# A change to a kernel

A Trainium2 kernel in Tile. Each change is traced through the code before it is run; then its result is given, and at the end why.

## The inputs

From the reference program:

~~~python
D_MODEL = 2048
BATCH = 1
SEQ = 256
DEPTH = 1
MLA_HEADS = 8
MLA_Q_RANK = 512
MLA_KV_RANK = 256
MLA_NOPE_DIM = 128
MLA_ROPE_DIM = 64
MLA_QK_DIM = MLA_NOPE_DIM + MLA_ROPE_DIM
MLA_V_DIM = 128
MLA_WIDTH = MLA_HEADS * MLA_V_DIM
ROPE_THETA = 10000.0
Q_BLOCK = 128
NEG_INF = -1e30
GLA_HEADS = 4
GLA_VALUE_DIM = D_MODEL // 2
GLA_KEY_DIM = GLA_VALUE_DIM // 2
GLA_HEAD_K = GLA_KEY_DIM // GLA_HEADS
GLA_HEAD_V = GLA_VALUE_DIM // GLA_HEADS
GLA_GATE_RANK = 16
GLA_GATE_TAU = 16.0
GLA_CHUNK = 64
MIX_WIDTH = MLA_WIDTH + GLA_VALUE_DIM
IN_SPLITS = (MLA_Q_RANK, MLA_KV_RANK, MLA_ROPE_DIM,
             GLA_KEY_DIM, GLA_KEY_DIM, GLA_VALUE_DIM, GLA_GATE_RANK, GLA_VALUE_DIM)
IN_COLS = sum(IN_SPLITS)
D_FF = -(-8 * D_MODEL // (3 * 256)) * 256
N_MOD = 6
RMS_EPS = 1e-6
N_META = 16
HEAD_DIM = 128
FOX_HEADS = 6
FOX_W = FOX_HEADS * HEAD_DIM
DIFF_HEADS = 4
DIFF_QK = 64
DIFF_V = 128
DIFF_W = DIFF_HEADS * DIFF_V
CONV_CH = 768
CONV_WIDTH = 31
D_FF_2 = 5632
O_FQ = 0
def setup_inputs(seed=0):
    out = dict(first_inputs(seed))
    for name, value in second_inputs(seed + 1).items():
        if name != "x":
            out[name + "_2"] = value
    return out
def setup_inputs(seed=0):
    import zlib
    import numpy as np
    out = dict(_drawn_inputs(seed))
    spreads = {}
    factors = {'g_pre_mix': 2.675,
     'g_post_mix': 3.994,
     'g_q': 8.0,
     'g_kv': 5.933,
     'g_gla': 13.775,
     'g_pre_ffn': 4.081,
     'g_post_ffn': 16.978,
     'b_f_2': 48.255,
     'lam_q1_2': 200.0,
     'lam_k1_2': 4.9,
     'lam_q2_2': 33.472,
     'lam_k2_2': 20.035,
     'g_sub_2': 53.874,
     'b_dw_2': 22.354,
     'ln_b_2': 119.866,
     'ln_g_2': 44.708,
     'g_pre_mix_2': 3.128,
     'g_post_mix_2': 12.417,
     'g_pre_ffn_2': 3.314,
     'g_post_ffn_2': 14.428}
    for name, (base, spread) in spreads.items():
        noise = np.random.default_rng([zlib.crc32(name.encode()), seed]).standard_normal(out[name].shape)
        drawn = base * np.exp(spread * noise) if base else spread * noise
        out[name] = __import__('jax').numpy.asarray(drawn.astype(out[name].dtype))
    for name, factor in factors.items():
        out[name] = (out[name] * factor).astype(out[name].dtype)
    return out
~~~

## The kernel

This version passes the check below. Parts that the changes do not touch are left out, as marked.

~~~python
import math
from collections import deque
from contextlib import ExitStack, contextmanager
import numpy as np
import concourse.bacc as bacc
import concourse.bass as bass
import concourse.tile as tile
from concourse import mybir
from concourse.bass_utils import run_bass_kernel_spmd
F32 = mybir.dt.float32
F32R = mybir.dt.float32r
BF16 = mybir.dt.bfloat16
# ... lines 13 to 18 left out
T = 256
D = 2048
KT = 16
NM = 16
# ... lines 23 to 30 stand in the diff
TWO_PI_7 = (6.25, 0.03271484375, 0.000469207763671875, 1.2516975402832031e-06,
            3.958120942115784e-09, 1.0231815394945443e-11, 2.1538326678737072e-14)
TWO_PI_12 = (6.28125, 0.0019350051879882812, 3.019813448190689e-07)
MAGIC = 12582912.0
INV_FREQ = np.array([
# ... lines 36 to 39 left out
], np.uint32).view(np.float32)
COLS = {}
_n = 0
for _name, _w in (
    ("b_ada", 96), ("g_pre_mix", 16), ("g_post_mix", 16), ("g_pre_ffn", 16), ("g_post_ffn", 16),
# ... lines 45 to 51 left out
NCOLS = _n
KC = {n: i * 128 for i, n in enumerate(("ident", "tri", "swap", "dup", "swapdup", "mask"))}
TILES2 = ([("ff", 0)] + [(k, i) for i in range(6) for k in ("ca", "cg")] + [("dv", i) for i in range(4)]
# ... lines 55 to 61 stand in the diff
EARLY1 = list(range(8, 16))
# ... lines 63 to 83 stand in the diff
                d[1] += 1
                if d[1] == len(stages):
                    i += 1
                else:
                    d[2] = t + lags[d[1]]
        due = [d for d in due if d[1] < len(stages)]
        t += 1
        yield
# ... lines 92 to 115 left out
class Sides:
    def __init__(self):
        self.q = deque()
    def add(self, gen):
        self.q.append(gen)
    def pump(self, n=1):
        while n and self.q:
            try:
                next(self.q[0])
                n -= 1
            except StopIteration:
                self.q.popleft()
    def drain(self):
        while self.q:
            self.pump(1)
class Kernel:
    RAW, PIECES = 4, 3
    def __init__(self, nc, tc, ctx, I, out, dbg=None):
        nc = Metered(nc)
        self.nc, self.tc, self.I, self.out, self.dbg = nc, tc, I, out, dbg
# ... lines 136 to 143 left out
        self.raw_pools = {"raw": (pool("raw", self.RAW), self.RAW)}
        self.n = 0
        self.items, self.next_dma, self.next_item = [], 0, 0
        self.used, self.raws, self.cur = {}, {}, None
        self.ready = deque()
        self.deferred = []
        self.yp = None
# ... lines 151 to 156 stand in the diff
    def nm(self, s):
        self.n += 1
        return f"{s}_{self.n}"
    @contextmanager
    def phase(self, h2=0, h1=0, f=False, raw=0, own=None):
        old = {k: getattr(self, k, None) for k in ("p2", "p1", "fp", "pc")}
        with ExitStack() as st:
# ... lines 164 to 172 left out
            if raw:
                self.raw_pools[own or "rawx"] = (pool("rawx", raw), raw)
                self.issue_dma()
            yield
        for k, v in old.items():
            setattr(self, k, v)
        if raw:
# ... lines 180 to 196 left out
    def ps(self, s="ps"):
        return self.pp.tile([128, 512], F32, tag="ps", name=self.nm(s))
    def col(self, name, i=0, n=1):
        o, w = COLS[name]
        return self.cols[:, o + i:o + i + n]
# ... lines 202 to 210 stand in the diff
            _, ap, _, key = self.items[j]
            if key == "raw" and j < self.more_until and "mix1b" in self.raw_pools and self.used[key] == self.RAW:
                key = "mix1b"
# ... lines 214 to 221 left out
            raw = pool.tile([128, 2048], F32, tag="raw", name=self.nm("raw"))
            self.nc.sync.dma_start(raw[:, :n], ap)
            self.raws[j] = (raw, key)
    def split_next(self):
        nc = self.nc
        while self.cur is None:
            if self.next_item == len(self.items):
# ... lines 229 to 231 left out
            kind, ap, info, _ = self.items[j]
            raw, key = self.raws.pop(j)
            if kind == "ada":
# ... lines 235 to 242 stand in the diff
                self.cur = [raw, list(info), 0, key]
        raw, left, o, key = self.cur
        n = left.pop(0)
        hi = self.wp.tile([128, 1024], F32R, tag="whi", name=self.nm("whi"))
        lo = self.wp.tile([128, 1024], F32R, tag="wlo", name=self.nm("wlo"))
        nc.scalar.copy(hi[:, :n], raw[:, o:o + n])
        def low():
            nc.vector.tensor_tensor(out=lo[:, :n], in0=raw[:, o:o + n], in1=hi[:, :n].bitcast(F32),
                                    op=ALU.subtract)
        if self.hold:
            self.held.append(low)
# ... lines 254 to 260 left out
        self.ready.append((hi, lo, n))
        return True
    def fill(self):
        while len(self.ready) < self.PIECES - 1 and self.split_next():
            pass
    def take(self):
        p = self.ready.popleft()
        self.fill()
        self.take_no += 1
# ... lines 270 to 300 stand in the diff
            raw, key = self.raws.pop(self.next_item)
            self.gemv(raw, *info)
            self.next_item += 1
# ... lines 304 to 309 left out
    def gemv(self, raw, v, j):
        c = v * 16 + j
        self.nc.vector.scalar_tensor_tensor(out=raw, in0=raw, scalar=1.0, in1=self.csilu, op0=ALU.mult,
                                            op1=ALU.mult, accum_out=self.ada[:, c:c + 1])
        if v < 2:
# ... lines 315 to 320 stand in the diff
                self.nc.vector.tensor_tensor(out=self.mod2, in0=self.ada[:, 80:96],
                                             in1=self.col("g_post_ffn", 0, 16), op=ALU.mult)
    def ada_bias(self, c, n):
        a = self.ada[:, c:c + n]
        self.nc.vector.tensor_tensor(out=a, in0=a, in1=self.col("b_ada", c, n), op=ALU.add)
    def mm3(self, ps, whi, wlo, xhi, xlo, start, stop, share=False):
        mm = self.nc.tensor.matmul
        mm(ps, whi, xhi, start=start, stop=False, skip_group_check=share)
        mm(ps, whi, xlo, start=False, stop=False, skip_group_check=share)
        mm(ps, wlo, xhi, start=False, stop=stop, skip_group_check=share)
    def split_hi_lo(self, dst, src, W, eng=None):
        self.nc.scalar.copy(dst[:, 0, :W], src)
        self.nc.vector.tensor_tensor(out=dst[:, 1, :W], in0=src, in1=dst[:, 0, :W].bitcast(F32), op=ALU.subtract)
    def rstd_from(self, ps, W, n, eps, out=None):
        nc = self.nc
        r = self.h1([128, W], s="rstd") if out is None else out
        nc.scalar.activation(r, ps, AF.Sqrt, scale=1.0 / n, bias=self.eps[eps])
        nc.vector.reciprocal(r, r)
        return r
    def plan(self):
        I = self.I
        self.prog = []
        rest, base = [], 0
        for c, (k0, k1) in enumerate(CHUNKS):
            slots = 2 * (k1 - k0)
            done = 0
            def share(i):
                nonlocal done
                while done < len(rest) * (i + 1) // slots:
                    done += 1
                    self.put_g2(rest[done - 1])
            for k in range(k0, k1):
                self.items.append(self.ada_item(1, k, "start"))
                share(2 * (k - k0))
# ... lines 355 to 362 stand in the diff
            n = 3 * (k1 - k0) // 2
# ... lines 364 to 370 stand in the diff
        self.add_w(I["w_uv"], (1024, 1024))
        for j in range(4):
# ... lines 373 to 386 stand in the diff
            self.add_w(I["w_out2"][n], (1024, 1024))
        self.ffn_items("2")
    def put_g2(self, it):
# ... lines 390 to 395 stand in the diff
        done = 0
        for i, it in enumerate(self.items[lo:hi]):
            out.append(it)
            want = round(sum(rates[:i + 1]) * len(adas) / sum(rates))
            out += adas[done:want]
            done = want
        self.items[lo:hi] = out
    def setup(self):
        nc, I = self.nc, self.I
        nc.sync.dma_start(self.csilu[0:1, :], I["c"])
        self.x = self.bp.tile([128, KT, L], F32, name="xres", tag="xres")
        self.cols = self.const([128, NCOLS], s="cols")
        nc.scalar.dma_start(self.cols, I["cols"])
        nc.vector.memset(self.c32, 0.0)
        self.ones = self.const([128, 128], s="ones")
        nc.vector.memset(self.ones, 1.0)
# ... lines 412 to 419 left out
        self.ada = self.const([128, 96], s="ada")
        self.cps = [self.ps("c") for _ in range(4)]
        for i, ps in enumerate(self.cps):
            nc.tensor.matmul(ps, self.ones[0:1, :], self.csilu[0:1, i * 512:i * 512 + 512], start=True, stop=True)
    def silu_c(self):
        nc = self.nc
        for i, ps in enumerate(self.cps):
            nc.scalar.activation(self.csilu[:, i * 512:i * 512 + 512], ps, AF.Silu)
        self.cps = None
        nc.scalar.activation(self.c32[:, :, 0], self.col("c", 0, 16), AF.Silu)
# ... lines 430 to 433 left out
    def load_consts(self):
        nc, I = self.nc, self.I
# ... lines 436 to 439 left out
        self.ident, self.tri, self.swap, self.dup, self.swapdup = (
            k("ident"), k("tri"), k("swap"), k("dup"), k("swapdup"))
# ... lines 442 to 446 left out
    def load_late(self):
        nc, I = self.nc, self.I
# ... lines 449 to 497 left out
    def block1(self):
        nc = self.nc
        x, W = self.x, T
        sides = Sides()
        with self.phase(own="mix1"):
# ... lines 503 to 509 left out
            with self.phase(h1=10, raw=4, own="start"):
# ... lines 511 to 518 left out
                for k in range(0, KT, 4):
# ... lines 520 to 523 left out
                    sums.append(t)
                self.silu_c()
                rstd = self.h1([128, W], s="rstd")
                nc.scalar.copy(rstd, self.rstd_cols(sums, W, D, 1e-6))
                self.early = []
                self.group_ready = self.early.append
# ... lines 530 to 532 left out
                def group_ready(k):
                    nc.vector.scalar_tensor_tensor(out=gs[:, k:k + 1], in0=self.ada[:, 16 + k:17 + k], scalar=1.0,
                                                   in1=self.col("g_pre_mix", k), op0=ALU.add, op1=ALU.mult)
                    self.h[k] = self.make_h(x[:, k, NM:L], rstd, gs[:, k:k + 1], W, self.ada[:, k:k + 1])
# ... lines 537 to 541 left out
                for it in self.prog[:self.n_main]:
                    if it == ("g1", 11):
                        self.load_late()
                    self.step(it)
# ... lines 546 to 549 left out
            with self.phase(h2=12, h1=13, own="mix1b", raw=1):
                self.kn = {}
                self.o = [None] * 16
                self.qn, self.qr = {}, {}
                sides.add(self.mla_pre())
                self.kra = self.h1([128, T], s="kra")
                nc.vector.memset(self.kra[64:128, :], 1.0)
                nc.scalar.copy(self.kra[0:80, :], self.g1[3][0:80, :T])
                sides.add(self.gate())
                for it in self.prog[self.n_main:]:
                    self.step(it)
# ... lines 561 to 573 stand in the diff
            k = it[1]
            h = self.h[k]
            for t in range(7):
# ... lines 577 to 580 left out
        _, c, p = it
        k0, k1 = CHUNKS[c]
        g, q = divmod(p, (k1 - k0) // 2)
        if q == 0:
            self.g2 = [self.ps("g2") for _ in range(2)]
        for b in range(2):
            ps = self.g2[b]
            for j in range(2):
                k = k0 + 2 * q + j
                h = self.h[k]
                first, last = k == k0, k == k1 - 1
                if g < 2:
                    for t in range(2):
                        w = slice(j * 512 + (2 * b + t) * 128, j * 512 + (2 * b + t) * 128 + 128)
                        self.mm3(ps[:, t * 256:t * 256 + 256], hi[:, w], lo[:, w], h[:, 0, :T], h[:, 1, :T],
                                 start=(first and t == 0), stop=last, share=True)
                else:
# ... lines 598 to 602 left out
                    mm(ps, h[:, 1, t], hi[:, w], start=False, stop=last)
            if last:
# ... lines 605 to 620 left out
    def make_h(self, xk, rstd, gcol, W, shift=None, heap=False):
# ... lines 622 to 641 left out
    def ntile2(self, outs, hs, W, offs, pump=None, lead=None):
# ... lines 643 to 664 left out
    def mla_pre(self):
        nc = self.nc
        W = T
        tiles = []
# ... lines 669 to 672 left out
        raw = [tiles[i // 2][:, (i % 2) * 256:(i % 2) * 256 + 256] for i in range(6)]
        self.cq, self.ckv = [], []
        res = []
        for lo, hi, nfeat in ((0, 4, 512), (4, 6, 256)):
# ... lines 677 to 683 left out
        for i, (lo, hi, nfeat, sq) in enumerate(res):
# ... lines 685 to 688 left out
        for lo, hi, nfeat, st in res:
# ... lines 690 to 712 left out
    def m_uv(self, sides):
        nc = self.nc
        pss = [[self.ps("vm"), self.ps("vm")], [self.ps("vm"), self.ps("vm")]]
        for k in range(2):
# ... lines 717 to 725 left out
            sides.pump(1)
        self.vm = [[None, None], [None, None]]
        for b in range(2):
            for c in range(2):
                v = self.h2([128, 512], s="vm")
                (nc.scalar.copy if c else nc.vector.tensor_copy)(v, pss[b][c])
                self.vm[b][c] = v
    def m_uq(self, sides, j):
        nc = self.nc
        for n in range(3):
            ps = self.ps("uq")
            for k in range(4):
                i = n * 4 + k
                if i % 6 == 0:
                    hi, lo, _ = self.take()
                c = slice((i % 6) * 128, (i % 6) * 128 + 128)
                self.mm3(ps[:, :T], hi[:, c], lo[:, c], self.cq[k][:, 0, :T], self.cq[k][:, 1, :T],
                         start=(k == 0), stop=(k == 3))
            if n < 2:
                if n == 0:
                    qn = self.hh([128, 2, L], F32, s="qn")
                t = qn[:, n, :T]
                nc.scalar.copy(t, ps[:, :T])
                self.qn[2 * j + n] = qn
            else:
                t = self.h1([128, T], s="q")
                nc.scalar.copy(t, ps[:, :T])
                t1 = self.h1([128, T], s="qc")
                nc.vector.tensor_tensor(out=t1, in0=t, in1=self.cos, op=ALU.mult)
                def fin(t=t, t1=t1):
                    p = self.ps("sw")
                    nc.tensor.matmul(p[:, :T], self.swap, t, start=True, stop=True)
                    nc.vector.tensor_tensor(out=t, in0=p[:, :T], in1=self.sin, op=ALU.mult)
# ... lines 759 to 765 stand in the diff
        nc = self.nc
        p = self.ps("krot")
        nc.tensor.matmul(p[:, 0:T], self.dup[0:64, :], self.kra[0:64, :], start=True, stop=True)
# ... lines 769 to 776 left out
        for b in range(2):
            z = self.ps("z")
            nc.tensor.matmul(z, self.kra[64:81, b * 128:b * 128 + 128], self.wgu[64:81, :], start=True, stop=True)
            zs.append(z)
        self.loga = []
        ts = []
        for b in range(2):
            t = self.h2([128, 512], s="absz")
            nc.scalar.activation(t, zs[b], AF.Abs)
            ts.append(t)
        for b in range(2):
            nc.scalar.activation(ts[b], ts[b], AF.Exp, scale=-1.0)
        for b in range(2):
            nc.scalar.activation(ts[b], ts[b], AF.Ln, bias=1.0)
        for b in range(2):
            nc.vector.scalar_tensor_tensor(out=ts[b], in0=zs[b], scalar=0.0, in1=ts[b], op0=ALU.min,
                                           op1=ALU.subtract)
        self.loga = ts
        yield
    def gla(self):
# ... lines 797 to 802 left out
        S = {}
        def st0(h):
# ... lines 805 to 818 left out
        def st1(h):
# ... lines 820 to 825 left out
        def st2(h):
# ... lines 827 to 843 left out
        def st3(h):
            d = S[h]
            pa, pb = self.ps("ds"), self.ps("ds2")
            outs = [pa[:, 0:256], pb[:, 0:256], pa[:, 256:512]]
# ... lines 848 to 852 left out
            nc.scalar.copy(st[0], outs[0])
# ... lines 854 to 857 left out
        def st4(h):
            d = S.pop(h)
# ... lines 860 to 862 left out
            for b in range(2):
                o = ps[:, b * 256:b * 256 + 256]
                mm(o, d["at"][:, b, :], self.vr[(h // 2) * 2 + b][:, hc], start=True, stop=True, skip_group_check=True)
                for n in ((1,) if b == 0 else (2, 3)):
                    p = slice((n % 2) * 64, (n % 2) * 64 + 64)
                    mm(o[p, :], d["qd"][:, n * 64:n * 64 + 64], d["st"][n - 1], start=False, stop=True,
                       skip_group_check=True)
# ... lines 870 to 874 left out
            nc.scalar.activation(ss, ss, AF.Sqrt, scale=1.0 / 256, bias=self.eps[1e-6])
            nc.vector.reciprocal(ss, ss)
            for b in range(2):
# ... lines 878 to 894 stand in the diff
                for b in range(2):
                    nc.tensor.transpose(ps[:, v * 256 + b * 128:v * 256 + b * 128 + 128],
                                        og[:, b * 256 + v * 128:b * 256 + v * 128 + 128], self.ident)
            for v in range(2):
# ... lines 899 to 905 stand in the diff
        mm = nc.tensor.matmul
        S = {}
        def st0(h):
            ps = self.ps("sc")
            r = slice((h % 2) * 64, (h % 2) * 64 + 64)
            qt, kt = self.qn.pop(h), self.kn.pop(h)
            qn, kn, qr, kr = qt[:, h % 2, :T], kt[:, h % 2, :T], self.qr[h // 2], self.krot
            mm(ps[:, 0:128], qn[:, 0:128], kn[:, 0:128], start=True, stop=False)
            mm(ps[:, 0:128], qr[r, 0:128], kr[r, 0:128], start=False, stop=False)
            mm(ps[:, 0:128], self.identb, self.maskb, start=False, stop=True)
            mm(ps[:, 128:384], qn[:, 128:256], kn, start=True, stop=False)
            mm(ps[:, 128:384], qr[r, 128:256], kr[r, :], start=False, stop=False)
            mm(ps[:, 256:384], self.identb, self.maskb, start=False, stop=True)
# ... lines 919 to 925 stand in the diff
            for i in range(3):
                nc.tensor.transpose(pt[:, i * 128:i * 128 + 128], p[:, i * 128:i * 128 + 128], self.ident)
            t = self.h2([128, 384], s="pT")
            nc.scalar.copy(t, pt[:, 0:384])
            S[h]["pT"] = t
        def st3(h):
            pT = S.pop(h)["pT"]
            ps = self.ps("pv")
            c = slice((h % 4) * 128, (h % 4) * 128 + 128)
            mm(ps[:, 0:256], self.vm[0][h // 4][:, c], pT[:, 0:256], start=True, stop=False)
            mm(ps[:, 128:256], self.vm[1][h // 4][:, c], pT[:, 256:384], start=False, stop=True)
# ... lines 937 to 951 stand in the diff
        for i, (a, b) in enumerate(segs):
            nc.vector.tensor_reduce(out=mx[:, i:i + 1], in_=ps[:, a:b], axis=AX.X, op=ALU.max, negate=True)
        if scale != 1.0:
            nc.vector.tensor_scalar(out=mx[:, 0:n], in0=mx[:, 0:n], scalar1=scale, scalar2=None, op0=ALU.mult)
        p = self.h2([128, 512], s="p")
        l = self.sm([128, 4], s="l")
# ... lines 958 to 964 stand in the diff
    def out_proj_a(self, sides, src, W):
        self.pss = [self.ps("o") for _ in range(4)]
        self.part(src, EARLY1 if W == T else EARLY2, W, True, sides)
        for s in sides:
            s.drain()
    def part(self, src, ks, W, first, sides=()):
        i = 0
        order = [(n, k) for k in ks for n in range(4)] if first else [(n, k) for n in range(4) for k in ks]
        for n, k in order:
# ... lines 974 to 976 left out
            while src[k] is None:
                for sd in sides:
                    sd.pump(1)
# ... lines 980 to 986 left out
            if i % 4 == 0:
                self.flush()
                for sd in sides:
                    sd.pump(1)
# ... lines 991 to 1021 left out
        nc.scalar.activation(f, src, AF.Copy, scale=self.gain(n))
        if n == KT - 2:
            nc.scalar.activation(self.dummy, self.eps[1e-6], AF.Sqrt)
    def rstd_cols(self, terms, W, n, eps):
        nc = self.nc
        mm = nc.tensor.matmul
        spans = [(a, min(128, W - a)) for a in range(0, W, 128)]
        ps = self.ps("sums")
# ... lines 1030 to 1036 left out
        if W % 128:
            parts.append((slice(0, W % 128), slice(full, full + 1)))
        for p, c in parts:
            nc.scalar.activation(r[p, c], ps[p, c], AF.Sqrt, scale=1.0 / n, bias=self.eps[eps][p])
        for p, c in parts:
            nc.vector.reciprocal(r[p, c], r[p, c])
        pr = self.ps("rstd")
        for i, (a, w) in enumerate(spans):
            mm(pr[:, a:a + w], r[0:w, i:i + 1].to_broadcast([w, 128]), self.ident[0:w, 0:w], start=True, stop=True,
               skip_group_check=True)
# ... lines 1047 to 1051 left out
    def release(self, n):
        while n and self.held:
            self.held.pop(0)()
            n -= 1
    def scale_f(self, k, n, W, rstd):
        f = self.f[:, k:k + n, :W]
        self.nc.vector.tensor_tensor(out=f, in0=f, in1=rstd.unsqueeze(1).to_broadcast([128, n, W]), op=ALU.mult)
# ... lines 1059 to 1061 left out
    def residual(self, W, off, stats, gain, shift=None):
        nc = self.nc
        Wx, o = stats
# ... lines 1065 to 1067 left out
        def hi(k):
            self.h[k] = h = self.hh([128, 2, L], s="h")
            nc.scalar.activation(h[:, 0, :Wx], self.x[:, k, o:o + Wx], AF.Copy, scale=gain(k))
        def lo(k):
# ... lines 1072 to 1079 stand in the diff
        self.scale_f(1, 1, W, rstd)
        lo(0)
        self.add_f(1, 1, W, off)
        hi(1)
        self.scale_f(2, 2, W, rstd)
        lo(1)
        self.add_f(2, 2, W, off)
        for k in range(0, KT, 2):
# ... lines 1088 to 1093 stand in the diff
            else:
                self.release(9)
                self.hold = False
# ... lines 1097 to 1099 left out
            for i in (k, k + 1):
                sq = self.h1([128, Wx], s="sq")
                nc.scalar.activation(sq, self.x[:, i, o:o + Wx], AF.Square)
                sqs.append(sq)
# ... lines 1104 to 1109 stand in the diff
        sq, self.r_sum = self.r_sum, None
        if sq is not None:
            W = self.r.shape[1]
            st = self.ps("st2")
            self.nc.tensor.matmul(st[:, :W], self.ones, sq, start=True, stop=True)
# ... lines 1115 to 1123 left out
    def ffn_items(self, pre):
        I = self.I
        for j0, nj in PARTS:
            for j in range(j0, j0 + nj):
                for c in range(2):
                    self.add_w(I[f"gu{pre}"][j, c], (1024, 1024))
            for n in range(KT):
                a = (nj + 1) // 2 * 128
                self.add_w(I[f"down{pre}"][PARTS.index((j0, nj))][n], (a, nj * 128 - a))
    def ffn_core(self, conv, gain, lead):
# ... lines 1134 to 1138 left out
        for pi, (j0, nj) in enumerate(PARTS):
            hid = []
            todo = deque()
            stages = [deque(), deque()]
# ... lines 1143 to 1206 left out
        if self.dbg is not None and name in self.dbg:
# ... lines 1208 to 1211 left out
    def in_proj2(self):
        self.sa, self.sb, self.sc, self.sd = [Sides() for _ in range(4)]
# ... lines 1214 to 1216 left out
        def pump():
            for sd in (self.sc, self.sb, self.sd):
                sd.pump(1)
            while self.sa.q and (self.nc.vector.columns - v0) / 0.96 < (self.nc.tensor.columns - t0) / 2.4 * ALPHA:
                self.sa.pump(1)
# ... lines 1222 to 1269 left out
    def evac2(self, what, ps):
        nc = self.nc
        kind, i = what
# ... lines 1273 to 1290 left out
        elif kind in ("fq", "dq"):
# ... lines 1292 to 1295 left out
        elif kind in ("fk", "dk"):
# ... lines 1297 to 1357 left out
        def add():
            g.tensor_tensor(out=y[2], in0=y[2], in1=product, op=ALU.add)
# ... lines 1360 to 1385 left out
    def conv_norm(self):
# ... lines 1387 to 1408 left out
        nc.tensor.matmul(st[:, :HQ], self.ones, sqs[0], start=True, stop=True)
# ... lines 1410 to 1412 left out
        for i in range(6):
            nc.vector.scalar_tensor_tensor(out=ys[i], in0=ys[i], scalar=self.col("ln_g_2", i), in1=rstd,
                                           op0=ALU.mult, op1=ALU.mult)
        for i in range(6):
            nc.scalar.activation(ys[i], ys[i], AF.Silu, bias=self.col("ln_b_2", i))
        yield
        for i in range(6):
            t = self.ytile()
            self.split_hi_lo(t, ys[i], HQ)
# ... lines 1422 to 1424 left out
    def fox(self):
        nc = self.nc
        mm = nc.tensor.matmul
        S = {}
        self.fhs = self.ps("fhs")
        def st0(h):
            q, k = self.u["fq", h], self.u["fk", h]
            e = self.ident[0:6, h:h + 1]
            ps = self.ps("fs")
            for b, (a, n) in enumerate(((0, 144), (144, 272))):
# ... lines 1435 to 1437 left out
                mm(o, self.cum[0:6, 16 + 128 * b:144 + 128 * b], e.to_broadcast([6, n]), start=False, stop=False)
                mm(o, e.to_broadcast([6, 128]), self.ncum[0:6, 0:n], start=False, stop=False)
# ... lines 1440 to 1442 left out
            mm(o, self.cum[0:6, 14:16], e.to_broadcast([6, 16]), start=False, stop=False)
            mm(o, e.to_broadcast([6, 2]), self.ncum[0:6, 0:16], start=False, stop=False)
            mm(o, self.identb[0:16, 14:16], self.maskb[0:16, 0:16], start=False, stop=True)
# ... lines 1446 to 1459 stand in the diff
        pt, pm = self.ps("pt"), self.ps("pm")
        tr = nc.tensor.transpose
        tr(pt[:, 0:128], p[:, 16:144], self.ident)
        tr(pt[:, 128:256], p[:, 160:288], self.ident)
        tr(pt[:, 256:384], p[:, 288:416], self.ident)
        tr(pm[0:16, 0:128], p[:, 0:16], self.ident)
        tr(pm[0:16, 128:256], p[:, 144:160], self.ident)
        t = self.h2([128, 384], s="pT")
        m = self.h1([128, 256], s="pm")
        nc.scalar.copy(t, pt[:, 0:384])
        nc.vector.tensor_copy(m[0:16, :], pm[0:16, 0:256])
        return t, m
    def fox_pv(self, h, v, pT, pm):
        nc = self.nc
        mm = nc.tensor.matmul
        ps = self.ps("fo")
# ... lines 1476 to 1479 left out
        nc.scalar.copy(t[:, 0, 2:HQ], ps[:, 2:HQ])
        nc.vector.tensor_tensor(out=t[:, 1, 2:HQ], in0=ps[:, 2:HQ], in1=t[:, 0, 2:HQ].bitcast(F32),
                                op=ALU.subtract)
        self.yt[h] = t
    def small_softmax(self, ps, n, scale):
# ... lines 1485 to 1490 left out
        v.tensor_tensor(out=p[0:2], in0=s3, in1=mx[0:2, 0:n].unsqueeze(2).to_broadcast([2, n, 16]),
                        op=ALU.subtract)
        nc.scalar.activation(p[0:2], p[0:2], AF.Exp, scale=scale)
# ... lines 1494 to 1499 left out
        mm = nc.tensor.matmul
# ... lines 1501 to 1522 left out
    def diff(self):
        nc = self.nc
        v = nc.vector
        mm = nc.tensor.matmul
        sc = 64 ** -0.5
        S = {}
        segs = ((0, 144), (144, 416))
        yb = [self.h2([128, 4, 128], s="yd") for _ in range(2)]
        yh = self.h2([128, 4, 128], s="ydh")
        def st0(h):
# ... lines 1533 to 1542 left out
        def st1(h):
# ... lines 1544 to 1560 left out
        def st1b(h):
            soft(h, 1)
# ... lines 1563 to 1572 left out
        def st2(h):
            S[h] = self.p_transpose(S[h])
        def st3(h):
# ... lines 1576 to 1619 left out
        for y, P in ((yb[0], slice(0, 128)), (yb[1], slice(0, 128)), (yh, slice(0, 2))):
# ... lines 1621 to 1644 left out
            v.reciprocal(ss, ss)
            v.tensor_tensor(out=ss, in0=ss, in1=k, op=ALU.mult)
            v.tensor_tensor(out=y[P], in0=y[P], in1=ss.unsqueeze(2).to_broadcast([P.stop, 4, 128]), op=ALU.mult)
# ... lines 1648 to 1650 left out
        for h in range(4):
            ps = self.ps("dT")
            nc.tensor.transpose(ps[:, 0:2], yh[0:2, h], self.ident[0:2, 0:2])
            nc.tensor.transpose(ps[:, 2:130], yb[0][:, h], self.ident)
            nc.tensor.transpose(ps[:, 130:258], yb[1][:, h], self.ident)
            t = self.ytile()
            nc.scalar.activation(t[:, 0, :HQ], ps[:, :HQ], AF.Copy, scale=self.gsub)
            v.scalar_tensor_tensor(out=t[:, 1, :HQ], in0=ps[:, :HQ], scalar=self.gsub, in1=t[:, 0, :HQ].bitcast(F32),
                                   op0=ALU.mult, op1=ALU.subtract)
            self.y[6 + h] = t
            yield
    def run(self):
# ... lines 1663 to 1665 left out
        mod, gf, mod2 = [self.const([128, 16], s="mod") for _ in range(3)]
        self.mod2 = mod2
        at = lambda t, o=0: (lambda k: t[:, o + k:o + k + 1])
        with self.tc.tile_pool(name="csilu", bufs=1) as cs:
            self.csilu = cs.tile([128, D], F32, name="csilu", tag="csilu")
            self.c32 = cs.tile([128, 16, 32], F32, name="c32", tag="c32")
            self.arows = cs.tile([128, 512], F32, name="arows", tag="arows")
# ... lines 1673 to 1675 left out
            with self.phase(f=True):
                with self.phase(h1=12):
                    v.tensor_tensor(out=mod, in0=self.ada[:, 32:48], in1=self.col("g_post_mix", 0, 16), op=ALU.mult)
# ... lines 1679 to 1688 stand in the diff
                    self.dump("ada", self.ada)
                    self.in_proj2_first(self.residual(T, NM, (L, 0), lambda k: self.col("g_pre_mix_2", k)))
                    self.dump("x2", self.x)
        with self.tc.tile_pool(name="y", bufs=15) as self.yp:
            with self.phase(h2=14, h1=26, own="mix2"):
                self.lambda_()
                self.in_proj2()
                self.out_proj_a([self.sc, self.sb, self.sd, self.sa], self.y, HQ)
            g = lambda n: (lambda k: self.col(n, k))
# ... lines 1698 to 1705 left out
def tiles_of(w, k_order=None):
    K, N = w.shape
    t = w.reshape(K // 128, 128, N // 128, 128).transpose(2, 1, 0, 3)
    return t if k_order is None else t[:, :, k_order]
def cols_of(v):
    return v.reshape(-1, 128).T
# ... lines 1712 to 1717 left out
def blocks(b):
    return np.stack(b, 1).reshape(128, len(b) // 16, 2048).transpose(1, 0, 2)
def pair_layout(ts):
    return blocks([t[:, k] for k in range(16) for t in ts])
def ffn_layout(p, gate, up, down):
# ... lines 1723 to 1726 left out
    out = {f"gu{p}": np.concatenate(gu).reshape(FF, 2, 128, 2048)}
    for i, (j0, nj) in enumerate(PARTS):
        out[f"down{p}_{i}"] = d[:, :, j0:j0 + nj].reshape(16, 128, nj * 128)
    return out
def layouts(i):
    f = np.float32
    a = {}
    a["x"] = i["x"][0].T.reshape(16, 128, 256).transpose(1, 0, 2)
    a["meta"] = i["meta_tokens_2"].T.reshape(16, 128, 16).transpose(1, 0, 2)
# ... lines 1736 to 1743 stand in the diff
    g2 = np.concatenate([qg, kg, vg, rg], 1).reshape(16, 128, 6, 512)
    a["w_g2"] = np.concatenate([g2[k0:k1].transpose(2, 0, 1, 3).reshape(-1, 128, 512) for k0, k1 in CHUNKS]
                               ).reshape(24, 4, 128, 512).transpose(0, 2, 1, 3).reshape(24, 128, 2048)
    a["w_uk"] = tiles_of(i["w_uk"][0]).transpose(1, 0, 2, 3).reshape(128, 2048)
    a["w_uv"] = i["w_uv"][0].reshape(2, 128, 1024).transpose(1, 0, 2).reshape(128, 2048)
    uq = i["w_uq"][0].reshape(512, 8, 192)
    uqs = []
    for j in range(4):
        rope = np.concatenate([uq[:, 2 * j, 128:], uq[:, 2 * j + 1, 128:]], 1)
        t = tiles_of(np.concatenate([uq[:, 2 * j, :128], uq[:, 2 * j + 1, :128], rope], 1))
        uqs.append(t.transpose(1, 0, 2, 3).reshape(128, 1536))
    a["w_uq"] = np.stack(uqs)
# ... lines 1756 to 1758 left out
    base = dict(fq=0, fk=768, fv=1536, dq=2310, dk=2822, dv=3334, ca=3846, cg=4614)
    ts = []
    for k, n in TILES2:
        if k == "ff":
            c = w[:, 2304:2310]
            c = np.concatenate([c] * 21 + [c[:, :2]], 1)
        else:
            c = w[:, base[k] + 128 * n:base[k] + 128 * n + 128]
        ts.append(tiles_of(c)[0])
    a["w_in2"] = np.concatenate([pair_layout(ts[:FIRST2])] + [pair_layout(ts[n:n + 2]) for n in range(FIRST2, 43, 2)])
    a["w_out2"] = out_layout(i["w_out_2"][0], EARLY2, LATE2)
    a.update(ffn_layout("2", i["w_gate_2"][0], i["w_up_2"][0], i["w_down_2"][0]))
    cols = np.zeros((128, NCOLS), f)
    def put(name, v):
        o, n = COLS[name]
        cols[:, o:o + n] = v.reshape(128, n)
    for n in ("b_ada", "g_pre_mix", "g_post_mix", "g_pre_ffn", "g_post_ffn", "g_q", "g_kv", "g_pre_mix_2",
              "g_post_mix_2", "g_pre_ffn_2", "g_post_ffn_2", "g_sub_2", "b_dw_2", "ln_g_2", "ln_b_2"):
        put(n, cols_of(i[n][0]))
    put("w_dw_2", i["w_dw_2"][0].reshape(31, 6, 128).transpose(2, 1, 0))
    put("w_ffn_conv_2", i["w_ffn_conv_2"][0].reshape(3, FF, 128).transpose(2, 1, 0))
# ... lines 1780 to 1797 left out
def build(nc, arrays, dbg=None):
    I = {}
    for name, v in arrays.items():
        I[name] = nc.dram_tensor(f"in_{name}", list(v.shape), mybir.dt.from_np(v.dtype), kind="ExternalInput").ap()
# ... lines 1802 to 1815 left out
~~~

## The check

Each version is built for the chip and then run in the instruction-level simulator with its race detector on. The run must end, and the outputs must be finite and agree with the reference within bounds. A version can fail by a data race, a semaphore race, a deadlock, NaN or inf, wrong values, a read of memory that it has not written, or a refusal by the build. The simulator fills memory that was never written with NaN and refuses most reads of bytes that still belong to an earlier tile. Tile gives a tile its slot at its first write; tiles of one tag take their slots in the order in which the code first writes them, while other ready work may be reordered; a deadlock over slots is found when the kernel is built. The race detector takes semaphore waits and drains, with what follows from them, as order. Queue order serves between TensorE's matmuls and transposes, except in the row-tile case below; on another engine it does not order a compute instruction's write after an earlier compute instruction's read, whatever the distance. It also counts as data races, when nothing orders them, two engines on one PSUM bank and 32-partition quadrant, reads included; two matmuls from different row tiles of one tiling mode into one bank and quadrant; and two Pool instructions in which different Q7 cores both read or both write the same 16 partitions, the cores being counted from each operand's start partition. A wait on an engine's compute instruction covers its earlier compute instructions. Most reads of SBUF or PSUM bytes last written under another tensor's name are refused, padding included.

## Change 1, to the kernel above

~~~diff
--- before.py
+++ after.py
@@ -23,8 +23,9 @@
 L = T + NM
 HQ = L - 14
 FF = 44
-PE_ADA = (2, 4)
-ADA_ORDER = [2] * 16 + [4] * 16 + [3] * 16
+QUADS = ((0, 2), (0, 3), (2, 0), (2, 1), (2, 2), (2, 3), (4, 0), (4, 1), (4, 2), (4, 3), (3, 3))
+QUAD_FIRST = [1, 1, 1, 1, 1, 1, 1, 1, 1, 1, 1, 1, 1, 1, 1, 1, 1, 1, 1, 1, 1, 1, 1, 1, 1, 1, 1, 1, 0, 0, 0, 0, 0, 0, 0, 0, 0, 0, 0, 0]
+FFN_ADA = (3, 2, 2, 1)
 CHUNKS = ((0, 2), (2, 6), (6, 10), (10, 16))
 PARTS = ((0, 15), (15, 15), (30, 14))
 NEG = -1.0e30
@@ -55,7 +56,10 @@
           + [(k, i) for i in range(4) for k in ("dq", "dk")] + [("fv", i) for i in range(6)]
           + [(k, i) for i in range(6) for k in ("fq", "fk")])
 MORE = 40
-ADA_RATE = (16, 16, 20, 20, 10)
+ADA_AT = [0, 0, 0, 0, 0, 0, 0, 0, 0, 0, 0, 0, 2, 2, 1, 2, 2, 2, 1, 1, 2, 1, 2, 2, 1, 3, 2, 1, 2, 1, 1, 1, 1, 0, 1, 1, 0, 1, 2, 0, 1, 1]
+FOX_LAGS = (1, 1, 1, 1, 2)
+MLA_LAGS, MLA_EVERY = (2, 1, 1, 2, 2), 2
+GLA_LAGS, GLA_EVERY = (0, 1, 1, 1, 1, 1, 1), 2
 FIRST, FIRST2 = 3, 5
 POOL_TAPS = 12
 ALPHA = 0.75
@@ -63,21 +67,14 @@
 LATE1 = list(range(8))
 EARLY2 = list(range(10, 16)) + list(range(6, 10)) + [0, 1, 2]
 LATE2 = [3, 4, 5]
-def pipe(items, stages, every=1):
-    n = len(items)
-    for t in range((n - 1) * every + len(stages)):
-        for s in reversed(range(len(stages))):
-            i, rest = divmod(t - s, every)
-            if rest == 0 and 0 <= i < n:
-                stages[s](items[i])
-        yield
-def stream(n, ready, stages, lags):
+def stream(n, ready, stages, lags, every=1):
     due = []
-    i = seen = t = 0
+    i = seen = t = free = 0
     while i < n or due:
-        while seen < n and ready(seen):
+        while seen < n and t >= free and ready(seen):
             due.append([seen, 0, t + lags[0]])
             seen += 1
+            free = t + every if every > 1 else t
         for d in due:
             if d[2] <= t:
                 stages[d[1]](d[0])
@@ -151,6 +148,7 @@
         self.left, self.piece = 0, None
         self.hold, self.held = False, []
         self.dma_limit = 1 << 30
+        self.on_quad = {}
         self.pending_ada, self.take_no, self.ada_due = None, 0, 0
         self.r_sum = None
         self.rx = self.const([128, L], s="rx")
@@ -202,9 +200,10 @@
     def add_w(self, ap, pieces, pool="raw"):
         self.items.append(("w", ap, pieces, pool))
     def ada_item(self, v, j, pool="raw"):
-        if v in PE_ADA:
-            return ("rows", self.I["w_ada_rows"][PE_ADA.index(v), j], (v, j), pool)
         return ("ada", self.I["w_ada"][v, j], (v, j), pool)
+    def quad_item(self, n, pool="raw"):
+        v, q = QUADS[n // 4]
+        return ("quad", self.I["w_quad"][n // 4, n % 4], (v, q, n % 4), pool)
     def issue_dma(self):
         while self.next_dma < min(len(self.items), self.dma_limit):
             j = self.next_dma
@@ -235,8 +234,8 @@
                 self.gemv(raw, *info)
                 self.used[key] -= 1
                 self.issue_dma()
-            elif kind == "rows":
-                self.rows(raw, *info)
+            elif kind == "quad":
+                self.quad(raw, *info)
                 self.used[key] -= 1
                 self.issue_dma()
             else:
@@ -270,31 +269,32 @@
         if self.pending_ada and self.take_no >= self.ada_due:
             self.finish_ada()
         return p
-    def rows(self, raw, v, j):
+    def quad(self, raw, v, q, i):
         mm = self.nc.tensor.matmul
-        last = j == (15 if v > 0 else 3)
-        if j == 0:
+        if i == 0:
             self.pa = self.ps("pa")
         for g in range(4):
-            mm(self.pa[32 * g:32 * g + 32, :], self.c32[:, j if v > 0 else 4 * j + g, :],
-               raw[:, 512 * g:512 * g + 512], start=(j == 0), stop=last, skip_group_check=True)
-        if last:
+            mm(self.pa[32 * g:32 * g + 32, :], self.c32[:, 4 * i + g, :], raw[:, 512 * g:512 * g + 512],
+               start=(i == 0), stop=(i == 3), skip_group_check=True)
+        if i == 3:
+            self.finish_ada()
             self.nc.scalar.copy(self.arows, self.pa)
-            def fin(v=v):
+            def fin():
                 ps = self.ps("pa2")
-                n, c = (4, v * 16) if v > 0 else (1, -4 * v)
-                for i in range(4):
-                    mm(ps[:, i:4 * n:4], self.arows[:, i * 128:i * 128 + 128],
-                       self.ident[:, 0:128:32] if v > 0 else self.ones[:, 0:1],
-                       start=(i == 0), stop=True, skip_group_check=True)
-                self.nc.vector.tensor_tensor(out=self.ada[:, c:c + 4 * n], in0=ps[:, 0:4 * n],
-                                             in1=self.col("b_ada", c, 4 * n), op=ALU.add)
+                for t in range(4):
+                    mm(ps[:, t:t + 1], self.arows[:, t * 128:t * 128 + 128], self.ones[:, 0:1],
+                       start=(t == 0), stop=True, skip_group_check=True)
+                c = v * 16 + 4 * q
+                self.nc.vector.tensor_tensor(out=self.ada[:, c:c + 4], in0=ps[:, 0:4],
+                                             in1=self.col("b_ada", c, 4), op=ALU.add)
+                if (v, q) in self.on_quad:
+                    self.on_quad[v, q]()
             self.pending_ada = fin
             self.ada_due = self.take_no + 2
     def finish_ada(self):
-        if self.pending_ada:
-            self.pending_ada()
-            self.pending_ada = None
+        f, self.pending_ada = self.pending_ada, None
+        if f:
+            f()
     def gemv_first(self):
         while self.items[self.next_item][0] == "ada":
             info = self.items[self.next_item][2]
@@ -315,6 +315,8 @@
             self.ada_bias(c, 1)
             if v == 0 or j >= 8:
                 self.group_ready(j)
+        elif v == 3 and j == 11:
+            self.ada_bias(v * 16, 12)
         elif j == 15:
             self.ada_bias(v * 16, 16)
             if v == 5:
@@ -355,8 +357,7 @@
                 if k < 8:
                     self.items.append(self.ada_item(0, k, "start"))
                 if 3 <= k < 11:
-                    q, i = divmod(k + 5, 4)
-                    self.items.append(("rows", I["w_shift"][q - 2, i], (-q, i), "start"))
+                    self.items.append(self.quad_item(k - 3, "start"))
                 share(2 * (k - k0) + 1)
                 self.add_w(I["w_g1"][k], (848,))
                 self.prog.append(("g1", k))
@@ -364,7 +365,6 @@
             rest = [(c, i, base + i) for i in range(n)]
             base += n
         self.n_main = len(self.prog)
-        lo = len(self.items)
         for it in rest:
             self.put_g2(it)
         self.add_w(I["w_uk"], (1024, 1024))
@@ -373,14 +373,15 @@
             self.add_w(I["w_uq"][j], (768, 768))
         for n in range(16):
             self.add_w(I["w_out"][n], (1024, 1024))
-        both = [self.ada_item(v, ADA_ORDER[:i].count(v)) for i, v in enumerate(ADA_ORDER)]
+        both = [self.quad_item(8 + sum(QUAD_FIRST[:i])) if f else self.ada_item(3, i - sum(QUAD_FIRST[:i]))
+                for i, f in enumerate(QUAD_FIRST)]
         self.more_until = len(self.items) + MORE
-        n = len(self.items) - 1 - lo
-        self.spread(lo, lo + n, both, (ADA_RATE[0],) * len(rest) + (ADA_RATE[1],) * 2 + (ADA_RATE[2],) * 4
-                    + (ADA_RATE[3],) * 2 + (ADA_RATE[4],) * 13)
+        self.place(len(self.items) - 1, both, ADA_AT)
         n = len(self.items)
         self.ffn_items("")
-        self.spread(n + 2, n + 80, [self.ada_item(5, j) for j in range(16)])
+        self.place(n + len(FFN_ADA), [self.quad_item(36 + i) for i in range(8)], FFN_ADA)
+        n += 16
+        self.spread(n, n + 78, [self.ada_item(5, j) for j in range(16)])
         for i in range(43):
             self.add_w(I["w_in2"][i], (1024, 1024))
         for n in range(KT):
@@ -390,6 +391,13 @@
         c, i, j = it
         self.add_w(self.I["w_g2"][j], (1024, 1024))
         self.prog += [("g2", c, 2 * i), ("g2", c, 2 * i + 1)]
+    def place(self, end, adas, counts):
+        lo = end - len(counts)
+        out = []
+        for it, n in zip(self.items[lo:end], counts):
+            out += [it] + adas[:n]
+            adas = adas[n:]
+        self.items[lo:end] = out
     def spread(self, lo, hi, adas, rates=None):
         rates = rates or (1,) * (hi - lo)
         out = []
@@ -561,13 +569,13 @@
                     sides.pump(1)
                 self.h = None
                 sides.add(self.gla())
-                sides.add(self.gla_out())
                 self.m_uk(sides)
                 self.m_uv(sides)
-                sides.add(self.mla())
+                heads = Sides()
+                heads.add(self.mla())
                 for j in range(4):
-                    self.m_uq(sides, j)
-                self.out_proj_a([sides], self.o, T)
+                    self.m_uq([sides, heads], j)
+                self.out_proj_a([sides, heads], self.o, T)
     def step(self, it):
         hi, lo, n = self.take()
         if it[0] == "g1":
@@ -759,7 +767,8 @@
                     nc.vector.tensor_tensor(out=t1, in0=t1, in1=t, op=ALU.add)
                     self.qr[j] = t1
                 self.deferred.append(fin)
-            sides.pump(1)
+            for sd in sides:
+                sd.pump(1)
             if n == 0:
                 self.flush()
     def gate(self):
@@ -878,17 +887,13 @@
                 nc.vector.tensor_scalar(out=og[:, b * 256:b * 256 + 256], in0=ps[:, b * 256:b * 256 + 256],
                                         scalar1=ss[:, b:b + 1], scalar2=None, op0=ALU.mult)
             self.gla_o[h] = og
-        yield from pipe(range(4), [st0, st1, st2, st3, st4], 2)
-    def gla_out(self):
-        nc = self.nc
-        S = {}
-        def s0(h):
+        def st5(h):
             og = self.gla_o[h]
             for b in range(2):
                 s = slice(b * 256, b * 256 + 256)
                 nc.vector.tensor_tensor(out=og[:, s], in0=og[:, s],
                                         in1=self.vr[4 + (h // 2) * 2 + b][:, (h % 2) * 256:(h % 2) * 256 + 256], op=ALU.mult)
-        def s1(h):
+        def st6(h):
             og = self.gla_o.pop(h)
             ps = self.ps("gt")
             for v in range(2):
@@ -899,7 +904,7 @@
                 t = self.hh([128, 2, L], F32R, s="o")
                 self.split_hi_lo(t, ps[:, v * 256:v * 256 + 256], T)
                 self.o[8 + 2 * h + v] = t
-        yield from pipe(range(4), [s0, s1])
+        yield from stream(4, lambda h: True, [st0, st1, st2, st3, st4, st5, st6], GLA_LAGS, GLA_EVERY)
     def mla(self):
         nc = self.nc
         sc = 192 ** -0.5
@@ -919,7 +924,9 @@
             S[h] = dict(ps=ps)
         def st1(h):
             ps = S[h].pop("ps")
-            S[h]["p"] = self.softmax(ps, ((0, 128), (128, 384)), sc)
+            S[h]["p"] = self.softmax_exp(ps, ((0, 128), (128, 384)), sc)
+        def st1b(h):
+            S[h]["p"] = self.softmax_scale(*S[h]["p"])
         def st2(h):
             p = S[h].pop("p")
             pt = self.ps("pt")
@@ -937,15 +944,8 @@
             t = self.hh([128, 2, L], F32R, s="o")
             self.split_hi_lo(t, ps[:, :T], T)
             self.o[h] = t
-        stages = [st0, st1, st2, st3]
-        for t in range(8 + 3):
-            while t < 8 and t // 2 not in self.qr:
-                yield
-            for i in (3, 2, 1, 0):
-                if 0 <= t - i < 8:
-                    stages[i](t - i)
-            yield
-    def softmax(self, ps, segs, scale):
+        yield from stream(8, lambda h: h // 2 in self.qr, [st0, st1, st1b, st2, st3], MLA_LAGS, MLA_EVERY)
+    def softmax_exp(self, ps, segs, scale):
         nc = self.nc
         n = len(segs)
         mx = self.sm([128, 4], s="mx")
@@ -958,7 +958,10 @@
         for i, (a, b) in enumerate(segs):
             nc.scalar.activation(p[:, a:b], ps[:, a:b], AF.Exp, scale=scale, bias=mx[:, i:i + 1],
                                  accum_out=l[:, i:i + 1])
-        nc.vector.reciprocal(l[:, 0:n], l[:, 0:n])
+        return p, l, segs
+    def softmax_scale(self, p, l, segs):
+        nc = self.nc
+        nc.vector.reciprocal(l[:, 0:len(segs)], l[:, 0:len(segs)])
         for i, (a, b) in enumerate(segs):
             nc.vector.tensor_scalar(out=p[:, a:b], in0=p[:, a:b], scalar1=l[:, i:i + 1], scalar2=None, op0=ALU.mult)
         return p
@@ -1072,8 +1075,11 @@
             h = self.h[k]
             nc.vector.scalar_tensor_tensor(out=h[:, 1, :Wx], in0=self.x[:, k, o:o + Wx], scalar=gain(k),
                                            in1=h[:, 0, :Wx].bitcast(F32), op0=ALU.mult, op1=ALU.subtract)
+            if k < 12:
+                shift_columns(k)
+        def shift_columns(k):
             if shift is not None:
-                nc.gpsimd.tensor_copy(h[:, :, Wx:Wx + 2], shift[:, :, k:k + 1].to_broadcast([128, 2, 2]))
+                nc.gpsimd.tensor_copy(self.h[k][:, :, Wx:Wx + 2], shift[:, :, k:k + 1].to_broadcast([128, 2, 2]))
         self.scale_f(0, 1, W, rstd)
         self.add_f(0, 1, W, off)
         hi(0)
@@ -1088,6 +1094,9 @@
             if k + 4 < KT:
                 self.scale_f(k + 4, 2, W, rstd)
                 self.add_f(k + 4, 2, W, off, nc.gpsimd)
+            if k == 14:
+                shift_columns(12)
+                shift_columns(13)
             if k:
                 lo(k)
                 lo(k + 1)
@@ -1104,6 +1113,8 @@
                 if i:
                     nc.gpsimd.tensor_tensor(out=sqs[0], in0=sqs[0], in1=sq, op=ALU.add)
             yield
+        shift_columns(14)
+        shift_columns(15)
         self.r = self.rx[:, :Wx]
         self.r_sum = sqs[0]
     def finish_r(self):
@@ -1446,14 +1457,16 @@
             S[h] = ps
             del self.u["fq", h], self.u["fk", h]
         def st1(h):
-            S[h] = self.softmax(S[h], ((0, 144), (144, 416)), 1.0)
+            S[h] = self.softmax_exp(S[h], ((0, 144), (144, 416)), 1.0)
+        def st1b(h):
+            S[h] = self.softmax_scale(*S[h])
         def st2(h):
             S[h] = self.p_transpose(S[h])
         def st3(h):
             self.fox_pv(h, self.u["fv", h], *S.pop(h))
             if h == 2:
                 self.sb.add(self.fox_halo(0, 3))
-        yield from stream(6, lambda h: ("fk", h) in self.u, [st0, st1, st2, st3], (1, 1, 2, 2))
+        yield from stream(6, lambda h: ("fk", h) in self.u, [st0, st1, st1b, st2, st3], FOX_LAGS)
         yield from self.fox_halo(3, 3)
     def p_transpose(self, p):
         nc = self.nc
@@ -1679,10 +1692,17 @@
                     self.out_proj_b(self.o, T, at(mod))
                     self.o = None
                 with self.phase(h2=16, h1=12):
-                    v.scalar_tensor_tensor(out=gf, in0=self.ada[:, 64:80], scalar=1.0,
-                                           in1=self.col("g_pre_ffn", 0, 16), op0=ALU.add, op1=ALU.mult)
                     shift = self.const([128, 2, 16], F32R, s="shift")
-                    self.split_hi_lo(shift, self.ada[:, 48:64], 16)
+                    def gains(a, b):
+                        v.scalar_tensor_tensor(out=gf[:, a:b], in0=self.ada[:, 64 + a:64 + b], scalar=1.0,
+                                               in1=self.col("g_pre_ffn", a, b - a), op0=ALU.add, op1=ALU.mult)
+                    def shifts(a, b):
+                        nc.scalar.copy(shift[:, 0, a:b], self.ada[:, 48 + a:48 + b])
+                        v.tensor_tensor(out=shift[:, 1, a:b], in0=self.ada[:, 48 + a:48 + b],
+                                        in1=shift[:, 0, a:b].bitcast(F32), op=ALU.subtract)
+                    gains(0, 12)
+                    shifts(0, 12)
+                    self.on_quad = {(4, 3): lambda: gains(12, 16), (3, 3): lambda: shifts(12, 16)}
                     self.ffn_core(False, at(mod2), self.residual(T, NM, (T, NM), at(gf), shift))
                 with self.phase(h1=12):
                     self.dump("x1", self.x)
@@ -1736,8 +1756,8 @@
     a["c"] = i["c"]
     a["positions"] = i["positions"]
     a["w_ada"] = i["w_ada"][0].T.reshape(6, 16, 128, 2048)
-    a["w_shift"] = i["w_ada"][0][:, 1024:2048].reshape(4, 4, 128, 2, 512).transpose(3, 0, 2, 1, 4).reshape(2, 4, 128, 2048)
-    a["w_ada_rows"] = i["w_ada"][0].reshape(16, 128, 6, 2048).transpose(2, 0, 1, 3)[list(PE_ADA)]
+    a["w_quad"] = np.stack([i["w_ada"][0][:, v * 2048 + q * 512:v * 2048 + q * 512 + 512].reshape(4, 4, 128, 512)
+                            .transpose(0, 2, 1, 3).reshape(4, 128, 2048) for v, q in QUADS])
     w = i["w_in"][0]
     cq, ckv, kr, qg, kg, vg, ag, rg = np.split(w, np.cumsum((512, 256, 64, 512, 512, 1024, 16)), axis=1)
     a["w_g1"] = np.concatenate([cq, ckv, kr, ag], 1).reshape(16, 128, 848)
~~~

### Trace

1. Hunks in order.
- Constants: `QUADS` (11 pairs), `QUAD_FIRST`, `FFN_ADA`, `ADA_AT` and the lag tuples replace `PE_ADA`, `ADA_ORDER`, `ADA_RATE`.
- `pipe` goes; `stream` gains `every`.
- `on_quad`, `quad_item` and `quad` replace `rows`: PSUM tiles `pa` and `pa2`, plus `arows`, `c32`, `ada`.
- `finish_ada` clears its pending entry before calling it; `gemv` gets a bias case for v=3, j=11.
- `plan` uses `place`, and FFN items now carry 8 quad items.
- `block1` gives `mla` its own `Sides`; `m_uq` pumps a list.
- `gla` absorbs `gla_out` as st5 and st6; `mla` and `fox` split the softmax in two.
- `residual` writes the shift columns of h[12..15] late.
- `run` builds `gf` and `shift` in columns 0..11, then 12..15 by callback.
- `layouts` makes `w_quad` [11,4,128,2048].

2. Do the lists add up? `QUAD_FIRST` is 28 ones and 12 zeros. The early part uses `quad_item(k - 3)`, k=3..10, so n=0..7, quads (0,2) and (0,3). `both` uses n=8..35, quads (2,0)..(2,3) and (4,0)..(4,2), then `ada_item(3, 0..11)`. FFN uses n=36..43: (4,3) and (3,3). Every column group of v=2, 3, 4 is produced once.

3. `ADA_AT`: 12 zeros, then three tens summing to 16, 16 and 8; length 42, sum 40. After `n_main` come 9 g2 items, uk, uv, 4 uq and 16 out, 31 in all; `end` leaves out the last, so 30 stay, and 42 − 30 = 12 zeros fall on earlier items, which do not change. `FFN_ADA` sums to 8 over 4 items. The v=5 spread then starts at n+16, past the 12 entries now there.

4. Arithmetic of `quad`. `raw[p, 512g+c]` holds row (4i+g)·128+p, matching `reshape(4, 4, 128, 512).transpose(0, 2, 1, 3)`; the stationary operand is `c32[:, 4 * i + g, :]`. Only column 0 of `c32` is non-zero, so `pa` rows 0, 32, 64 and 96 hold the four partial sums and the rest zeros. The product with `ones[:, 0:1]` sums all 128 partitions of `arows`: column t is feature t·128+m of quad q, which goes to `ada[:, v*16+4q+t]`. All four `pa` matmuls with i=0 carry `start` in different quadrants. For `pa2` only t=0 carries it, and the Trainium skill's page on PSUM says later columns with clear bits are overwritten. The values hold.

5. Is `arows` overwritten before an older quad's `fin` reads it? At i==3 `self.finish_ada()` comes before `self.nc.scalar.copy(self.arows, self.pa)`, so the readers are in the program first and Tile orders the write behind them. `csilu`, `c32` and `arows` share the pool around the FFN phase, so all three still exist there.

6. `mod` reads `ada[:, 32:48]`: quad (2,3) is the 16th ada item, placed after uk, many takes earlier. `gains(0, 12)` needs (4,0)..(4,2), through the 28th, with the v=3 items and several w_out pieces behind it. `shifts(0, 12)` needs the v=3 bias: j=11 follows w_out 14, so it is handled before w_out 15 is split. Each write precedes its read.

7. Callbacks in FFN. With two pieces ready at phase entry (item 0), take 1 handles quad items 36, 37 and 38; take 3 handles 39 and 40. Item 39 completes (4,3), with `ada_due` two takes on, so `gains(12, 16)` is emitted at take 4. Takes 5 and 7 handle 41, 42 and 43; `shifts(12, 16)` comes at take 8.

8. Is `gf[:, 12]` read before take 4? The call of `hi(k + 2)` in the loop and the consumer in `ffn_core` are left out. Before the loop `hi(1)` is done, and `lo(k)` in trip k needs hi(k), so hi(12) falls in trip 10 or 12. If FFN's first group is `FIRST` = 3 pairs, k takes 6 blocks and a piece 8: finishing k=7 takes 6 pieces and finishing k=9 takes 8. Both exceed 4. With a one-pair group the count would be tighter; that layout is not printed.

9. Shift columns: h[12], h[13] get them in trip 14, and h[14], h[15] after the final `yield`. If the consumer runs matmuls of k right after trip k, h[12] would be read with two unwritten columns. If it keeps the generator one trip ahead, trip 14 precedes the matmuls of k=12 and the exhausting call precedes k=14. Finishing k=11 needs 9 takes, past take 8, so `shift` is written by then. The placement of both writes fits a one-ahead consumer exactly, but the deciding lines are left out.

10. PSUM in FFN: does `pa` deadlock? The pool size is unseen. Assuming eight slots, six lead accumulators, one `pa` and one `pa2` fill them; the first `pa` is freed by its copy into `arows`, which needs nothing from FFN. If rstd stays in a bank too, its last reader, `scale_f(14, ...)`, does not need `gf` or `pa2`. No cycle appears.

11. `stream` with `every=2`: `free = t + every` stops the `while` after one item, so GLA heads start at t=0, 2, 4, 6 and st6(3) runs at t=12. Older heads run first in a tick. Seven lags meet seven stages, five meet five for MLA and fox. With `every=1`, `free = t` leaves the old behaviour.

12. `mla` beside `gla`: could h2 slots run out? `qr[0]` appears only when the deferred `fin` is flushed in j=1, and GLA has by then had the pumps of m_uk and m_uv plus about four more; st5 and st6 release `og` per head instead of holding all four. m_uk's pumps are left out. In MLA st1..st2 span three ticks and starts are two apart, so about two p tiles and one or two pT live at once. Nothing printed exceeds the slots.

13. `out_proj_a` drains both `Sides`; `part` flushes `deferred` at its fourth trip, so `qr[3]` exists and `heads` ends. The softmax tuple `p, l, segs` is unpacked in st1b, and p is returned before st2 transposes it.

14. `more_until` covers all 40 inserted items and stops before FFN. Prefetch at the end of mix1b stays far below it, as 25 items still follow out_proj_a.

15. No definite fault on the printed lines. The riskiest access is the matmul read of h[12..15] shift columns, closed by `if k == 14: shift_columns(12)` only with a consumer one trip ahead; the take counts fit that. The forecast is a pass, with an unwritten read as the main alternative.

Verdict before the run: it passes the check (chance of passing: 75 in 100).

### Result

The version deadlocked.

~~~text
DeadlockException: Deadlock detected!
Tile pa2_858_4559 (needed by I-4560, InstMatmult from kernel.py::105) is waiting for a slot of tag 'ps' of pool 'psum' (bufs=8); all of that tag's slots are held by gu_814_4342, gu_815_4343, gu_816_4344, gu_817_4345, gu_818_4346, gu_819_4347, pa_847_4502, rstd_822_4357.
Tile whi_861_4602 (needed by I-4604, InstTensorCopy from kernel.py::247) is waiting for a slot of tag 'whi' of pool 'wsplit' (bufs=3); all of that tag's slots are held by whi_839_4449, whi_849_4509, whi_855_4553.
Tile raw_859_4594 (needed by I-4595, InstDMACopy from kernel.py::222) is waiting for a slot of tag 'raw' of pool 'raw' (bufs=4); all of that tag's slots are held by raw_841_4453, raw_846_4500, raw_848_4507, raw_857_4557.
If the tiles on a line above must be live at the same time, raise bufs= for their tag or give some of them another tag.
  line 1832, in kernel: build(nc, arrays)
  line 1827, in build: with tile.TileContext(nc) as tc, ExitStack() as ctx, tc.manual_schedule():
~~~

## Trying a fix

Eight `ps` slots are full: six `gu`, `rstd_822`, `pa_847`; the first line has `pa2_858` waiting. Take 3 handles quad item 39, which completes (4,3) and leaves `fin` pending, and then item 40, whose `i == 0` creates `pa_847` for (3,3). Take 4 runs the old `fin`, so `pa2_858` needs a ninth slot. `pa_847` is freed only after items 41 to 43, later in the code; `rstd_822` likely only by the later `scale_f(14, ...)`, queued on the Vector engine behind `fin`'s own read of `pa2`. The `whi` and `raw` lines follow from this stall. The change's FFN quads set it off; step 10 missed that the next `pa` opens first. A repair can finish the pending quad before opening another. Doing so in `quad` covers every phase and keeps the item order.

~~~diff
--- before.py
+++ after.py
@@ -273,4 +273,5 @@
         mm = self.nc.tensor.matmul
         if i == 0:
+            self.finish_ada()
             self.pa = self.ps("pa")
         for g in range(4):
~~~

With six `gu` tiles and `rstd`, one slot now serves `pa`, `pa2`, `pa` in turn, each freed by an instruction already earlier in the code. `gains(12, 16)` moves to take 3, still before its readers. `shifts(12, 16)` stays at take 8; the tile numbers put trip 14 after take 9. The count is exactly eight, so one unseen `ps` tile would still block, and a value or race fault could have been hidden. Chance of passing: 80 in 100.

The patched version passed the check.

The pass confirms that, once `self.finish_ada()` runs before a new `pa`, eight `ps` slots suffice; the patched version was not run on a chip. The patch cures the fault. Where the next quad opens before the two-take delay is over, the pending step now runs early, at that opening. The role of `scale_f(14, ...)`, marked likely, and the trip count in the forecast rest on left-out lines; no run tested either alone.

## Why change 1 failed

The rule comes from the message: a tile gets a slot of its tag only when one is free, and a holder whose release stands behind the waiting instruction frees none. Before the change, `plan` spread only `ada_item(5, j)` over the FFN items. Those go through `gemv`, which runs on VectorE and takes no PSUM tile in its printed lines, so no deferred ada step asked for a bank there.

On a chip. The build stops while the instructions are being ordered, so no program exists and nothing reaches a chip.

The trace in hindsight. Step 10 went wrong in "six lead accumulators, one `pa` and one `pa2` fill them" and in "No cycle appears", and the forecast of step 15 rests on it. What it says of the first `pa`, that of (4,3), is true, but step 7 had already placed items 39 and 40 in one take. Step 10 counted one `pa`, and never compared `ada_due` with the next quad's opening.

It also dismissed the bank kept by rstd because `scale_f(14, ...)` needs neither `gf` nor `pa2`. That asks only about data, not about the order of instructions on VectorE.

The sum 6 + 1 + 1 + 1 = 9 was within reach under the step's own assumption of eight slots: `pr = self.ps("rstd")` is printed, and the step counted the six accumulators itself.

Step 7's placing of (4,3)'s `fin` in take 4 agrees with the message, and the slot doubts of step 12 did not materialise: the patched version passed.

To carry over. When a deferred step needs a tile of its own, list which tiles of that tag are open when it asks, including any opened since it was deferred. If they fill the slots, at least one of them must have a release that can run without the deferred step.
